# A change to a kernel

A Trainium2 kernel in Tile. Each change is traced through the code before it is run; then its result is given, and at the end why.

## The inputs

From the reference program:

~~~python
D_MODEL = 1024
BATCH = 1
SEQ = 256
DEPTH = 2
HEAD_DIM = 64
N_RWKV_HEADS = 8
D_RWKV = N_RWKV_HEADS * HEAD_DIM
N_DIFF_HEADS = 4
D_DIFF = N_DIFF_HEADS * 2 * HEAD_DIM
DECAY_LORA = 64
AAA_LORA = 64
GATE_LORA = 128
RWKV_COLS = 3 * D_RWKV + DECAY_LORA + AAA_LORA + GATE_LORA
AB_COLS = RWKV_COLS + 3 * D_DIFF
RWKV_GN_EPS = 64e-5
ROPE_THETA = 500000.0
ROPE_DIM = HEAD_DIM // 4
Q_BLOCK = 128
CHUNK = 128
GMLP_GROUPS = 8
D_GMLP = D_MODEL
D_FF = 2816
CONV_W = 3
N_AB = (DEPTH + 1) // 2
N_C = DEPTH // 2
DEEPNORM_ALPHA = (2 * DEPTH) ** 0.25
DEEPNORM_BETA = (8 * DEPTH) ** -0.25
GRID_W = 64
CTX_LEN = 256
EPS = 1e-6
NEG_BIG = -1e30
LB_FLOOR = 1e-30
N_BRANCH = 3
BRANCH_WIDTH = D_MODEL // 2
FOURIER_GROUPS = 4
FOURIER_WIDTH = BRANCH_WIDTH
FOURIER_GROUP_DIM = FOURIER_WIDTH // FOURIER_GROUPS
ATTN_HEADS = BRANCH_WIDTH // HEAD_DIM
ATTN_KV_HEADS = ATTN_HEADS // 4
ATTN_WIDTH = ATTN_HEADS * HEAD_DIM
KV_WIDTH = ATTN_KV_HEADS * HEAD_DIM
WINDOW = 128
BLOCK = 128
def setup_inputs(seed=0):
    out = dict(first_inputs(seed))
    for name, value in second_inputs(seed + 1).items():
        if name != "x":
            out[name + "_2"] = value
    return out
def setup_inputs(seed=0):
    import zlib
    import numpy as np
    out = dict(_drawn_inputs(seed))
    spreads = {}
    factors = {'ab_w2': 8.0,
     'ab_k_k': 8.0,
     'ab_k_a': 7.64,
     'ab_lnx_g': 7.168,
     'ab_lnx_b': 8.0,
     'ab_lam_q1': 4.671,
     'ab_lam_k1': 7.075,
     'ab_lam_q2': 4.602,
     'ab_lam_k2': 6.369,
     'ab_subln_g': 5.317,
     'c_b_in': 8.0,
     'c_ln_g': 6.485,
     'c_ln_b': 8.0,
     'c_b_s': 4.903,
     'ln1_b': 3.574,
     'ffn_conv_b': 8.0,
     'ln2_b': 3.637,
     'ctx_2': 3.973,
     'norm1_g_2': 8.0,
     'norm2_g_2': 4.62,
     'q_norm_g_2': 8.0,
     'k_norm_g_2': 8.0,
     'attn_sink_2': 8.0,
     'hgrn_lb_logits_2': 8.0,
     'hgrn_norm_g_2': 8.0}
    for name, (base, spread) in spreads.items():
        noise = np.random.default_rng([zlib.crc32(name.encode()), seed]).standard_normal(out[name].shape)
        drawn = base * np.exp(spread * noise) if base else spread * noise
        out[name] = __import__('jax').numpy.asarray(drawn.astype(out[name].dtype))
    for name, factor in factors.items():
        out[name] = (out[name] * factor).astype(out[name].dtype)
    return out
~~~

## The kernel

This version passes the check below. Parts that the changes do not touch are left out, as marked.

~~~python
import math
from contextlib import ExitStack
import numpy as np
import concourse.bass as bass
import concourse.tile as tile
from concourse import mybir
F32 = mybir.dt.float32
F32R = mybir.dt.float32r
U8 = mybir.dt.uint8
AF = mybir.ActivationFunctionType
ALU = mybir.AluOpType
AX = mybir.AxisListType
PSUM = bass.MemoryType.PSUM
D = 1024
S = 256
KC = D // 128
D_FF = 2816
FC = D_FF // 128
FF_GROUPS = ((0, 8), (8, 8), (16, 6))
ALPHA = math.sqrt(2.0)
NEG = -1e30
QPERM = (0, 4, 1, 5, 2, 6, 3, 7)
DECAY_C = -0.5 * math.exp(-0.5)
COLS = (
# ... lines 25 to 34 left out
COL_AT = {}
# ... lines 36 to 39 left out
NCOLS = _o
ROWS = [("lnx_g", 512), ("lnx_b", 512), ("subln", 128), ("lam", 256)]
ROWS2 = [("qn0", 64), ("qn1", 64), ("kn0", 64), ("kn1", 64), ("sink0", 8), ("sink1", 8)]
ROWS3 = [("c_b_v", 1024), ("c_b_s", 1024)]
def _offs(rows):
    at, o = {}, 0
    for n, c in rows:
        at[n] = (o, c)
        o += c
    return at, o
ROW_AT, NROWS = _offs(ROWS)
ROW2_AT, NROWS2 = _offs(ROWS2)
ROW3_AT, NROWS3 = _offs(ROWS3)
def _pack_b(w):
    k, n = w.shape
    return np.ascontiguousarray(
        w.reshape(k // 128, 128, n // 128, 128).transpose(2, 1, 0, 3)
    ).reshape(n // 128, 128, k)
def _pack_a(w):
    k, n = w.shape
    return np.ascontiguousarray(
        w.reshape(k // 512, 4, 128, n // 256, 256).transpose(3, 0, 2, 1, 4)
    ).reshape(n // 256 * (k // 512), 128, 1024)
def _pack_c(w):
    k, n = w.shape
    return np.ascontiguousarray(
        w.reshape(k // 256, 2, 128, n // 512, 512).transpose(3, 0, 2, 1, 4)
    ).reshape(n // 512 * (k // 256), 128, 1024)
def _col(v):
    return np.asarray(v).reshape(-1, 128).T
# ... lines 70 to 194 left out
class Kern:
    def __init__(self, tc, A, out, es, upto=None, dbg=None):
# ... lines 197 to 201 left out
        mk = lambda n, b, **k: es.enter_context(tc.tile_pool(name=n, bufs=b, **k))
# ... lines 203 to 211 left out
    def tt(self, out, a, b, op, eng=None):
        (eng or self.dve).tensor_tensor(out, a, b, op)
    def mul(self, out, a, b, eng=None):
        (eng or self.dve).tensor_tensor(out, a, b, ALU.mult)
    def add(self, out, a, b, eng=None):
        (eng or self.dve).tensor_tensor(out, a, b, ALU.add)
    def sub(self, out, a, b, eng=None):
        (eng or self.dve).tensor_tensor(out, a, b, ALU.subtract)
    def ts(self, out, a, s1, s2=None, op0=ALU.mult, op1=ALU.add, eng=None):
        if s2 is None:
            (eng or self.dve).tensor_scalar(out, a, s1, None, op0)
        else:
            (eng or self.dve).tensor_scalar(out, a, s1, s2, op0, op1)
    def stt(self, out, a, s, b, op0, op1):
        self.dve.scalar_tensor_tensor(out, a, s, b, op0, op1)
    def fn(self, out, a, f, bias=0.0, scale=1.0, **k):
        self.act.activation(out, a, f, bias=bias, scale=scale, **k)
    def psum(self, pool, name):
        return pool.tile([128, 512], F32, name=name, tag=pool.name if hasattr(pool, "name") else name)
    def pmm(self):
        return self.pm.tile([128, 512], F32, name="mm")
    def pss(self):
        return self.pS.tile([128, 512], F32, name="ss")
    def pst(self):
        return self.pT.tile([128, 512], F32, name="st")
    def psf(self):
        return self.pF.tile([128, 512], F32, name="sf")
    def col(self, name, i=0, n=1):
        o, c = COL_AT[name]
        return self.cols[:, o + i:o + i + n]
    def mm(self, out, lhsT, rhs, start=True, stop=True, **k):
        return self.pe.matmul(out, lhsT, rhs, start=start, stop=stop, **k)
    def run_after(self, first, calls):
        for call in calls:
            with self.tc.high_priority():
                nxt = call()
            self.tc.add_manual_dep(
                nxt.ins, first.ins.name,
                mybir.DependencyInfo(mybir.DependencyClass.NoSync, mybir.DependencyReason.DATA), reason="mm_run")
            first = nxt
    def mm_run(self, calls):
        self.run_after(self.mm(*calls[0][:3], **calls[0][3]),
                       [lambda c=c: self.mm(*c[:3], **c[3]) for c in calls[1:]])
    def tr(self, out, in_):
        p = in_.shape[0]
        return self.pe.transpose(out, in_, self.ident[:p, :p])
    def rsqrt(self, out, v, eps):
        if eps:
            self.pool.tensor_scalar(out, v, eps, None, ALU.add)
        self.pool.tensor_tensor(out, out, self.mhalf.to_broadcast(list(out.shape)), ALU.pow)
    def dump(self, name, ap):
        if name in self.dbg:
            self.nc.sync.dma_start(self.dbg[name], ap)
    def consts(self):
        nc, A, cp = self.nc, self.A, self.cp
        dq = nc.gpsimd
        def ld(name, src, shape, dt=F32, q=None):
            t = cp.tile(shape, dt, name=name)
            (q or dq).dma_start(t, src)
            return t
        self.cols = ld("cols", A["cols"], [128, NCOLS])
        self.ident = ld("ident", A["k_ident"], [128, 128])
# ... lines 274 to 276 left out
        self.mhalf = cp.tile([128, 1], F32, name="mhalf")
        self.pool.memset(self.mhalf, -0.5)
        self.ones = cp.tile([128, 128], F32, name="ones")
        self.pool.memset(self.ones, 1.0)
        self.q4 = ld("q4", A["k_q4"], [128, 1])
    def wload(self, ap, n=1024, pool=None, eng=None):
        raw = self.wr.tile([128, 1024], F32, name="wraw")
        self.nc.sync.dma_start(raw[:, :n], ap)
        hi = (pool or self.wh).tile([128, 1024], F32R, name="whi")
        lo = (pool or self.wl).tile([128, 1024], F32R, name="wlo")
        self.split(hi[:, :n], lo[:, :n], raw[:, :n], eng)
        return hi, lo
    def split(self, hi, lo, src, eng=None):
        self.act.copy(hi, src)
        self.sub(lo, src, hi.bitcast(F32), eng)
    def w_stat(self, out, hi, lo, xh, xl, nk, start=True, stop=True, k0=0):
        for k in range(nk):
            wh, wl = hi[:, k * 128:(k + 1) * 128], lo[:, k * 128:(k + 1) * 128]
            a, b = xh[:, k0 + k], xl[:, k0 + k]
            self.mm(out, wh, a, start=start and k == 0, stop=False)
            self.mm(out, wh, b, start=False, stop=False)
            self.mm(out, wl, a, start=False, stop=stop and k == nk - 1)
    def w_stat_steps(self, out, hi, lo, xh, xl, nk):
        for k in range(0, nk, 2):
            self.w_stat(out, hi[:, k * 128:], lo[:, k * 128:], xh, xl, 2, k == 0, k == nk - 2, k)
            yield
    def w_stat_k(self, items, xh, xl, nk=KC):
        for k in range(nk):
            for out, hi, lo, first in items:
                wh, wl = hi[:, k * 128:(k + 1) * 128], lo[:, k * 128:(k + 1) * 128]
                a, b = xh[:, k], xl[:, k]
                self.mm(out, wh, a, start=first and k == 0, stop=False, skip_group_check=True)
                self.mm(out, wh, b, start=False, stop=False, skip_group_check=True)
                self.mm(out, wl, a, start=False, stop=k == nk - 1, skip_group_check=True)
    def w_mov(self, outs, hi, lo, xh, xl, nk, ncol, toks, first, last, k0=0):
        for i, t in enumerate(toks):
            for k in range(nk):
                wh, wl = hi[:, k * ncol:(k + 1) * ncol], lo[:, k * ncol:(k + 1) * ncol]
                a, b = xh[:, k0 + k, t * 128:(t + 1) * 128], xl[:, k0 + k, t * 128:(t + 1) * 128]
                self.mm(outs[i], a, wh, start=first and i % 2 == 0 and k == 0, stop=False, skip_group_check=True)
                self.mm(outs[i], a, wl, start=False, stop=False, skip_group_check=True)
                self.mm(outs[i], b, wh, start=False, stop=last and k == nk - 1, skip_group_check=True)
    def w_wide(self, out, hi, lo, xh, xl, k0, t, first, last):
        for k in range(2):
            wh, wl = hi[:, k * 512:(k + 1) * 512], lo[:, k * 512:(k + 1) * 512]
            a, b = (x[:, k0 + k, t * 128:(t + 1) * 128] for x in (xh, xl))
            self.mm(out, a, wh, start=first and k == 0, stop=False)
            self.mm(out, a, wl, start=False, stop=False)
            self.mm(out, b, wh, start=False, stop=last and k == 1)
    def wide_gemm(self, w, cb, xh, xl):
        banks = [self.pmm(), self.pmm()]
        for kk in range(4):
            hi, lo = self.wload(w[cb * 4 + kk])
            for t in range(2):
                self.w_wide(banks[t], hi, lo, xh, xl, 2 * kk, t, kk == 0, kk == 3)
        return banks
    def nat_gemm(self, w, cb, xh, xl, toks, nh=2):
        banks = [self.pmm() for _ in range(len(toks) // 2)]
        outs = [banks[i // 2][:, (i % 2) * 256:(i % 2) * 256 + 256] for i in range(len(toks))]
        for h in range(nh):
            hi, lo = self.wload(w[cb * nh + h])
            self.w_mov(outs, hi, lo, xh, xl, 4, 256, toks, h == 0, h == nh - 1, k0=4 * h)
        return [b.rearrange("p (t c) -> p t c", t=2) for b in banks]
    def first_block(self):
        tc, nc, A = self.tc, self.nc, self.A
        with ExitStack() as es:
            mk = lambda n, b: es.enter_context(tc.tile_pool(name=n, bufs=b))
# ... lines 344 to 346 left out
            z = fz.tile([128, 2 * D], F32, name="z")
            xh = self.fx.tile([128, KC, S], F32R, name="xh")
            xl = self.fx.tile([128, KC, S], F32R, name="xl")
            with tc.tile_pool(name="xt", bufs=1) as xp:
                xraw = xp.tile([128, KC * S], F32, name="xraw")
# ... lines 352 to 361 left out
            yh, yl, late = self.mix0(xh, xl, head, fz.tile([128, 512], F32, name="y1"))
# ... lines 363 to 365 left out
            self.hw = self.hw_es.enter_context(tc.tile_pool(name="hw", bufs=2, side="right"))
# ... lines 367 to 371 left out
            with tc.tile_pool(name="gy", bufs=1) as yp:
# ... lines 373 to 380 left out
    def norm_rows(self, i):
        rows = self.lr.tile([128, 2, D], F32, name="lrow")
        self.nc.sync.dma_start(rows.rearrange("p a c -> p (a c)"),
                                 self.A["lnrows"][i:i + 1].partition_broadcast(128))
        return rows
# ... lines 386 to 402 left out
    def z_add(self, z, cb, t, ps, scale):
        zs = z[:, t * D + cb * 512:t * D + cb * 512 + 512]
        self.stt(zs, zs, scale, ps, ALU.mult, ALU.add)
    def layer_norm(self, z, nm, l, rows, final=None):
# ... lines 407 to 413 left out
        for t in range(2):
            st = lp.tile([128, 2, 6], F32, name=f"st{t}")
            mv = lp.tile([128, 2], F32, name=f"mv{t}")
            rs = lp.tile([128, 1], F32, name=f"rs{t}")
# ... lines 418 to 428 left out
        if not final:
            xh = self.fx.tile([128, KC, S], F32R, name="xh")
            xl = self.fx.tile([128, KC, S], F32R, name="xl")
        for k in range(KC):
# ... lines 433 to 438 left out
            xf = lp.tile([128, S], F32, name="xf", bufs=3)
# ... lines 440 to 453 left out
    def do_later(self, n):
        for _ in range(min(n, len(self.later))):
            self.later.pop(0)()
    def conv_ffn(self, l, xh, xl, z, hook):
        A = self.A
        with ExitStack() as es:
            mk = lambda n, b: es.enter_context(self.tc.tile_pool(name=n, bufs=b))
            hp, gp = mk("ffh", 2), mk("ffg", 2)
            for c0, n in FF_GROUPS:
                hh = hp.tile([128, 8, S], F32R, name="hh")
                hl = hp.tile([128, 8, S], F32R, name="hl")
                for cp in range(n // 2):
# ... lines 466 to 476 left out
                    gt = gp.tile([128, 2, S + 2], F32, name="gt")
                    self.pool.memset(gt[:, :, 0:2], 0.0)
                    self.act.copy(gt[:, :, 2:], banks[0].rearrange("p (j t) -> p j t", j=2))
                    cv = gp.tile([128, 2, S], F32, name="cv")
# ... lines 481 to 486 left out
                    th = gp.tile([128, 2, S], F32, name="th")
# ... lines 488 to 513 left out
    def gmlp(self, yp, xh, xl):
        A, nc = self.A, self.nc
        with ExitStack() as es:
            mk = lambda n, b: es.enter_context(self.tc.tile_pool(name=n, bufs=b))
            gp, rp, tp = mk("gm", 1), mk("gr", 1), mk("gt", 2)
            wst = gp.tile([128, 8, 128], F32, name="wst")
            nc.sync.dma_start(wst, A["w_s"].rearrange("p (g t) -> p g t", g=8))
            triu = gp.tile([128, 128], F32, name="triu")
            nc.sync.dma_start(triu, A["k_triu"])
            rows = gp.tile([128, NROWS3], F32, name="rows3")
            nc.sync.dma_start(rows, A["rows3"].partition_broadcast(128))
            bv, bs = rows[:, :1024], rows[:, 1024:].rearrange("p (g t) -> p g t", g=8)
            v = gp.tile([128, 2, D], F32, name="v")
            uT = gp.tile([128, KC, S], F32, name="uT")
# ... lines 528 to 534 left out
            st = rp.tile([128, 2, 2, 6], F32, name="st")
            mv = rp.tile([128, 2, 2], F32, name="mv")
            rs = rp.tile([128, 2], F32, name="rs")
# ... lines 538 to 559 left out
            yh = yp.tile([128, KC, S], F32R, name="yh")
            yl = yp.tile([128, KC, S], F32R, name="yl")
            def mix(kp):
                ps = self.pst()
                m = tp.tile([128, 2, 2, 128], F32, name="m")
# ... lines 565 to 584 left out
    def shift_mix(self, pool, bank, chunks, tag):
        n = len(chunks)
        pr = pool.tile([128, 2, S + 1], F32, name="pr")
        self.pool.memset(pr[:, :, 0:1], 0.0)
        self.act.copy(pr[:, :n, 1:], bank.rearrange("p (j t) -> p j t", j=2)[:, :n])
        d = pool.tile([128, 2, S], F32, name="d")
        self.sub(d[:, :n], pr[:, :n, 0:S], pr[:, :n, 1:])
        xs = pool.tile([128, 2, S], F32, name=tag)
        for j, c in enumerate(chunks):
            self.stt(xs[:, j], d[:, j], self.col("mu", c), pr[:, j, 1:], ALU.mult, ALU.add)
        return xs
    def mix0(self, xh, xl, head, y1):
        A, nc, tc = self.A, self.nc, self.tc
        with ExitStack() as es:
            mk = lambda n, b, e=es: e.enter_context(tc.tile_pool(name=n, bufs=b))
            wk = mk("wk", 1)
            rows = wk.tile([128, NROWS], F32, name="rows")
            row = lambda n: rows[:, ROW_AT[n][0]:ROW_AT[n][0] + ROW_AT[n][1]]
            wmask = wk.tile([128, 512], F32, name="wmask")
            wlev = wk.tile([128, 6, 64], F32, name="wlev")
            ident2 = wk.tile([128, 64], F32, name="ident2")
            rope = wk.tile([128, 2, 2, 8], F32, name="rope")
            reset = wk.tile([128, S], F32, name="reset")
            self.pool.memset(reset, 1.0)
            self.pool.memset(reset.rearrange("p (c t) -> p c t", t=64)[:, :, 0:1], 0.0)
            hc = wk.tile([128, 4, 4], F32, name="hc")
# ... lines 611 to 614 left out
            ar = wk.tile([128, 4, 2, 256], F32, name="ar")
            bt = wk.tile([128, 4, S], F32, name="bt")
            kt = wk.tile([128, 4, S], F32, name="kt")
            vn = wk.tile([128, 2, 512], F32, name="vn")
            bn = wk.tile([128, 2, 512], F32, name="bn")
            kn = wk.tile([128, 2, 512], F32, name="kn")
            gn = wk.tile([128, 2, 512], F32, name="gn")
            pend = wk.tile([128, 4, 4], F32, name="pend")
            bon = wk.tile([128, 2, 8], F32, name="bon")
            wr = A["w_rwkv"]
            def proj(chunks, tiles=(None, None)):
                ps = self.pmm()
                for j, c in enumerate(chunks):
                    hi, lo = tiles[j] or self.wload(wr[c])
                    self.w_stat(ps[:, j * 256:(j + 1) * 256], hi, lo, xh, xl, KC)
                return ps
            df = mk("df", 1)
            qT = df.tile([128, 4, S], F32, name="qT")
            kT = df.tile([128, 4, S], F32, name="kT")
            vd = df.tile([128, 2, 512], F32, name="vd")
            with ExitStack() as es2:
# ... lines 636 to 638 left out
                wlora = p1.tile([128, 512], F32, name="wlora")
                nc.sync.dma_start(wlora, A["w_lora"])
                wg2 = p1.tile([128, 512], F32, name="wg2")
                nc.sync.dma_start(wg2, A["w_g2"])
                xsl = self.shift_mix(p1, proj((12, 13), head), (12, 13), "xsl")
                lt = p1.tile([128, 2, S], F32, name="lt")
# ... lines 645 to 651 left out
                for j in range(4):
# ... lines 653 to 658 left out
                    thw = pp.tile([128, S], F32, name="thw")
                    tha = pp.tile([128, S], F32, name="tha")
# ... lines 661 to 663 left out
                    G = pp.tile([128, S], F32, name="G")
                    self.dve.tensor_tensor_scan(G, reset, thw, 0.0, ALU.mult, ALU.add)
                    P = pp.tile([128, 4, 65], F32, name="P")
                    self.pool.memset(P[:, :, 0:1], 1.0)
                    self.fn(P[:, :, 1:65], G.rearrange("p (c t) -> p c t", t=64), AF.Exp)
                    Pi = pp.tile([128, S], F32, name="Pi")
                    self.fn(Pi, G, AF.Exp, scale=-1.0)
                    self.pool.tensor_copy(pend[:, j], P[:, :, 64])
                    kk = pp.tile([128, S], F32, name="kk")
                    self.ts(kk, k, self.col("k_k", j))
                    sq = pp.tile([128, S], F32, name="sq")
# ... lines 675 to 678 left out
                    rk = pp.tile([128, 4], F32, name="rk")
                    self.ts(rk, ps[:, 0:4], 1e-24, op0=ALU.max)
                    self.rsqrt(rk, rk, 0.0)
                    rb = pp.tile([128, 4, 64], F32, name="rb")
# ... lines 683 to 738 left out
            self.yh = self.fx.tile([128, KC, S], F32R, name="xh")
            self.yl = self.fx.tile([128, KC, S], F32R, name="xl")
# ... lines 741 to 745 left out
    def wkv(self, es, side, ar, bt, kt, vn, bn, kn, gn, pend, bon, wmask, wlev, ident2, row, y1):
        mk = lambda n, b: es.enter_context(self.tc.tile_pool(name=n, bufs=b))
        mp, qp = mk("wm", 16), mk("wq", 1)
        inv = ExitStack()
        tp = inv.enter_context(self.tc.tile_pool(name="wt", bufs=2))
        ap_ = inv.enter_context(self.tc.tile_pool(name="wa", bufs=1))
        Ms = [[], []]
        Q = [[None, None], [None, None]]
# ... lines 754 to 758 left out
        def each(f):
            calls = [lambda i=i, e=e: f(i, e) for i in range(4) for e in es_]
            self.run_after(calls[0](), calls[1:])
        turn = 0
        for t, g in groups:
            m0 = ap_.tile([128, 4, 64], F32, name=f"m0{t}{g}")
            for jj, j in enumerate((2 * g, 2 * g + 1)):
# ... lines 766 to 771 left out
                for i, ps in enumerate(banks):
                    for e in es_:
                        self.act.copy(m0[e, 2 * jj + i], ps[e, e])
                    m = mp.tile([128, 3, 128], F32, name="M")
                    self.mul(m.rearrange("p a b -> p (a b)"), ps[:, 128:512], wmask[:, 128:512])
                    Ms[t].append(m)
            q = qp.tile([128, 4, 64], F32, name=f"Q{t}{g}")
# ... lines 779 to 781 left out
        for t, g in groups:
            pt_ = v4(self.pst())
            each(lambda i, e: self.mm(pt_[e, i], Q[t][g][e, i], self.ident[e, e]))
            T = ap_.tile([128, 4, 64], F32, name=f"T{t}{g}")
            self.act.copy(T, pt_)
            Ts[t][g] = T
        for lev in range(1, 6):
            for t, g in groups:
                q, T = Q[t][g], Ts[t][g]
                N = tp.tile([128, 4, 64], F32, name="N", bufs=3)
# ... lines 792 to 794 left out
                Z = tp.tile([128, 4, 64], F32, name="Z", bufs=3)
# ... lines 796 to 811 left out
        for t in range(2):
# ... lines 813 to 815 left out
            X0 = cp.tile([128, 512], F32, name="X0")
            self.act.copy(X0, ps)
            X0s.append(X0)
            Us.append(cp.tile([128, 512], F32, name="U"))
        states = []
        def step(t, c):
# ... lines 822 to 844 left out
            sn = cp.tile([128, 4, 64], F32, name="S", bufs=4)
# ... lines 846 to 852 left out
        def y_start(t):
            py = [self.pmm(), self.pmm()]
            for h in range(8):
                self.mm(py[h % 2][:, o64(h)], Ms[t][h][:, 2], vn[:, t, hv(h)], start=h < 2, stop=False,
                        skip_group_check=True)
            return py
        def y_mm(t, py):
            M, U = Ms[t], Us[t]
            for c in range(2):
                for h in range(8 if t or c else 0):
                    j, e = je(h)
                    self.mm(py[h % 2][64 * c:64 * c + 64, o64(h)], ar[e, j, t, 128 + 64 * c:192 + 64 * c],
                            states[2 * t + c - 1][e, j], start=False, stop=False, skip_group_check=True)
            for h in range(8):
                self.mm(py[h % 2][:, o64(h)], M[h][:, 0], U[:, hv(h)], start=False, stop=True, skip_group_check=True)
        def y_norm(t, py, y=None):
            if y is None:
                y = cp.tile([128, 512], F32, name="y", bufs=1)
            yv = y.rearrange("p (h v) -> p h v", h=8)
            b8 = lambda ap: ap.unsqueeze(2).to_broadcast([128, 8, 64])
            s8 = cp.tile([128, 8], F32, name="s8")
# ... lines 874 to 878 left out
            sq = cp.tile([128, 512], F32, name="sq")
# ... lines 880 to 901 left out
        py = y_start(0)
# ... lines 903 to 908 left out
        py = y_start(1)
# ... lines 910 to 914 left out
    def to_feat(self, y, c0, t):
        ps = self.pst()
        for i in range(4):
            self.tr(ps[:, i * 128:(i + 1) * 128], y[:, i * 128:(i + 1) * 128])
        pv = ps.rearrange("p (i t) -> p i t", i=4)
        h = self.yh[:, c0:c0 + 4, t * 128:(t + 1) * 128]
        self.act.copy(h, pv)
        self.sub(self.yl[:, c0:c0 + 4, t * 128:(t + 1) * 128], pv, h.bitcast(F32))
    def diff_proj(self, df, dq, xh, xl, rope, qT, kT, vd):
        A = self.A
        for i, dst in ((0, qT), (1, kT)):
            n = dq.tile([128, 2, 512], F32, name="qn")
# ... lines 927 to 933 left out
            tmp = dq.tile([128, 4, 2, 8, 8], F32, name="tmp")
# ... lines 935 to 949 left out
    def diff_attn(self, da, d1, qT, kT, vd, row):
        lr = row("lam").rearrange("p (i d) -> p i d", d=64)
        lam = d1.tile([128, 2], F32, name="lam")
        lt = d1.tile([128, 2, 64], F32, name="ltmp")
# ... lines 954 to 956 left out
        nlam = d1.tile([128, 1], F32, name="nlam")
# ... lines 958 to 960 left out
        sg = d1.tile([128, 128], F32, name="sg")
        self.ts(sg, row("subln"), (1.0 - lam_init) * math.sqrt(128.0))
        def scores(t, h):
            nk = 128 * (t + 1)
            pv = [self.pmm(), self.pmm()]
            mx = da.tile([128, 2], F32, name="mx")
# ... lines 967 to 975 left out
            sm = da.tile([128, 2], F32, name="sm")
            E = da.tile([128, 2, S], F32, name="E")
# ... lines 978 to 981 left out
            at = da.tile([128, S], F32, name="at")
# ... lines 983 to 985 left out
        def values(t, h, at, po):
            nk = 128 * (t + 1)
            pt = self.pst()
            for k in range(t + 1):
                self.tr(pt[:, k * 128:(k + 1) * 128], at[:, k * 128:(k + 1) * 128])
            aT = da.tile([128, S], F32, name="aT")
            self.act.copy(aT[:, :nk], pt[:, :nk])
            for k in range(t + 1):
                self.mm(po[:, h * 128:(h + 1) * 128], aT[:, k * 128:(k + 1) * 128],
                        vd[:, k, h * 128:(h + 1) * 128], start=k == 0, stop=k == t)
        def finish(t, po):
            o = da.tile([128, 4, 128], F32, name="o", bufs=1)
            ss = da.tile([128, 4], F32, name="ssq")
            for h in range(4):
                self.fn(o[:, h], po[:, h * 128:(h + 1) * 128], AF.Square, accum_out=ss[:, h:h + 1])
            self.rsqrt(ss, ss, 128 * 1e-5)
            self.mul(o, po.rearrange("p (h d) -> p h d", h=4), ss.unsqueeze(2).to_broadcast([128, 4, 128]))
            self.mul(o, o, sg.unsqueeze(1).to_broadcast([128, 4, 128]))
            self.dump(f"yd{t}", o)
            return lambda: self.to_feat(o.rearrange("p h d -> p (h d)"), 4, t)
# ... lines 1006 to 1022 left out
    def modulation_setup(self):
        cp = self.cp
        c2 = cp.tile([128, KC, 2], F32, name="c2")
        t2 = cp.tile([128, KC, 2], F32, name="t2")
        self.pool.tensor_copy(c2[:, :, 0], self.col("c", 0, 8))
        self.pool.tensor_copy(c2[:, :, 1], self.col("c_ctx", 0, 8))
        self.fn(t2, c2, AF.Tanh, scale=0.5)
        self.ts(t2, t2, 0.5, 0.5)
        self.cs = cp.tile([128, KC, 32], F32, name="cs")
        self.pool.memset(self.cs, 0.0)
        self.mul(self.cs[:, :, 0:2], c2, t2)
        self.modT = [cp.tile([128, 48, 2], F32, name=f"mod{l}") for l in (0, 1)]
    def fill(self, n):
        while n and self.fillers:
            try:
                next(self.fillers[0])
                n -= 1
            except StopIteration:
                self.fillers.pop(0)
    def modulation(self, l, quads):
        for qd in quads:
            ps = self.psf()
            for k in range(KC):
                raws = []
                for i in range(2):
                    raw = self.wr.tile([128, 1024], F32, name="wraw")
# ... lines 1049 to 1055 left out
            m4 = self.wr.tile([128, 1024], F32, name="wraw")[:, :512]
# ... lines 1057 to 1066 left out
    def second_setup(self):
        A, nc = self.A, self.nc
        mk = lambda n, b: self.es.enter_context(self.tc.tile_pool(name=n, bufs=b, side="right"))
        cp = mk("c2", 1)
        self.X = cp.tile([128, KC, 2 * S], F32, name="X")
        self.hh = cp.tile([128, KC, 2 * S], F32R, name="hh2")
        self.hl = cp.tile([128, KC, 2 * S], F32R, name="hl2")
        def ld(name, src, shape, dt=F32):
            t = cp.tile(shape, dt, name=name)
            nc.sync.dma_start(t, src)
            return t
# ... lines 1078 to 1083 left out
        self.hmask = cp.tile([128, 7, 128], U8, name="hmask")
        with self.tc.tile_pool(name="hm", bufs=1, side="right") as hp:
            hm = hp.tile([128, 7, 128], F32, name="hm")
# ... lines 1087 to 1089 left out
        self.g1 = cp.tile([128, 2, KC, 2], F32, name="g1")
# ... lines 1091 to 1096 left out
    def lower_bounds(self, cp):
        l0, l1 = self.col("lb0", 0, 8), self.col("lb1", 0, 8)
        e = cp.tile([128, 2, 8], F32, name="lbe")
        m = cp.tile([128, 8], F32, name="lbm")
# ... lines 1101 to 1106 left out
        p = cp.tile([128, 2, 8], F32, name="lbp")
        self.mul(p, e, m.unsqueeze(1).to_broadcast([128, 2, 8]))
        lb = cp.tile([128, 2, 8], F32, name="lb")
# ... lines 1110 to 1112 left out
        co = cp.tile([128, 4, 2, 8], F32, name="lbc")
# ... lines 1114 to 1120 left out
    def norm_pool(self):
        return self.tc.tile_pool(name="an", bufs=2, side="right")
    def ss_new(self):
        self.ssb, self.ssq, self.ss_open = self.pst(), [], set()
    def ss_chunk(self, ap, k, s):
        sl = slice(s * S, s * S + S)
        sq = ap.tile([128, S], F32, name=f"sq{s}", bufs=4)
# ... lines 1128 to 1138 left out
    def norm_half(self, ap, l, n, s):
        mod, o, sl = self.modT[l], 24 * (n - 1), slice(s * S, s * S + S)
        A = ap.tile([128, KC], F32, name="A")
        self.stt(A, mod[:, o + 8:o + 16, s], 1.0, self.col(f"n{n}g{l}", 0, 8), ALU.add, ALU.mult)
        part = ap.tile([128, S], F32, name="v")
# ... lines 1144 to 1147 left out
        rs = ap.tile([128, 2], F32, name="rs")
# ... lines 1149 to 1151 left out
        for t in range(2):
            dg = ap.tile([128, 128], F32, name="dg")
            self.ts(dg, self.ident, rs[:, t:t + 1])
            self.mm(bc[:, t * 128:(t + 1) * 128], self.ones, dg)
        for k in range(KC):
            v = ap.tile([128, S], F32, name="v")
            f = ap.tile([128, S], F32, name="f")
# ... lines 1159 to 1168 left out
    def head_gemm(self, banks, tiles, T, x_first=True):
        halves = range(T // S) if x_first else reversed(range(T // S))
        for s in halves:
            sl = slice(s * S, s * S + S)
            self.w_stat_k([(b[:, sl], hi, lo, True) for b, (hi, lo) in zip(banks, tiles)],
                          self.hh[:, :, sl], self.hl[:, :, sl])
    def head_load(self, w):
        self.head_es = ExitStack()
        pool = self.head_es.enter_context(self.tc.tile_pool(name="hw", bufs=2, side="right"))
        return lambda: [self.wload(w[c], pool=pool if c < 2 else None) for c in range(3)]
    def res_chunks(self, l, m, T, w, xh, xl, gate, norm=None, head=None, out=None):
        halves = [slice(s * S, s * S + S) for s in range(T // S)]
        tail = 3 if norm and T > S else 0
        def res(c, ps, s):
            sl = halves[s]
            self.stt(self.X[:, c, sl], ps[:, sl], gate(c, s), self.X[:, c, sl], ALU.mult, ALU.add)
            if norm:
                self.ss_chunk(ap, c, s)
            if out and c in (3, 6, 7):
                self.store(out, *{3: (0, 4), 6: (4, 3), 7: (7, 1)}[c])
        with ExitStack() as es:
# ... lines 1190 to 1210 left out
            for s in range(len(halves)):
                sl = halves[s]
                for c, (hi, lo), ps in todo:
                    self.w_stat(ps[:, sl], hi, lo, xh[:, :, sl], xl[:, :, sl], KC)
# ... lines 1215 to 1219 left out
    def layer(self, l, head=None):
        tc, A = self.tc, self.A
        T = 2 * S if l == 0 else S
        ns, nt = T // S, T // 128
        self.ts(self.g1[:, l], self.modT[l][:, 16:24], 0.5)
        mk = lambda e, n, b, **k: e.enter_context(tc.tile_pool(name=n, bufs=b, **k))
        hh, hl = self.hh, self.hl
        with ExitStack() as es:
# ... lines 1228 to 1230 left out
            brA = [bp.tile([128, 4, T], F32R, name=f"brA{p}") for p in "hl"]
            es4 = ExitStack()
            vp = mk(es4, "vp", 1)
            brB = [vp.tile([128, 4, T], F32R, name=f"brB{p}") for p in "hl"]
            vn = vp.tile([128, 4, 512], F32, name="vn")
# ... lines 1236 to 1239 left out
            with ExitStack() as es1:
                right = mk(es1, "fo1", 1, side="right"), mk(es1, "fob", 2, side="right")
                with ExitStack() as es2:
# ... lines 1243 to 1249 left out
                    for t in range(4):
                        for _ in range(ns):
                            next(fo)
                        next(at)
                    next(fo, None)
                    es1.close()
                    acc = mk(es3, "acc", 1, side="right").tile([128, KC, T], F32, name="acc")
                    side = self.merge(l, 0, T, brA, acc, tgp)
                    steps = 0
                    for _ in at:
                        for _ in range(2 // ns):
                            next(side, None)
                        steps += 1
# ... lines 1263 to 1266 left out
            brA = [bp.tile([128, 4, T], F32R, name=f"brA{p}") for p in "hl"]
# ... lines 1268 to 1271 left out
            mx = [mp.tile([128, KC, T], F32R, name=f"m{p}") for p in "hl"]
# ... lines 1273 to 1277 left out
        with ExitStack() as es:
            up, rp = mk(es, "ff", 2), mk(es, "fr", 2)
            for g in range(4):
                uh = up.tile([128, KC, T], F32R, name="uh")
                ul = up.tile([128, KC, T], F32R, name="ul")
                def act(c, ps):
                    r = rp.tile([128, T], F32, name="r")
                    q = rp.tile([128, T], F32, name="q", bufs=1)
                    self.fn(r, ps[:, :T], AF.Relu)
                    self.mul(q, r, r)
                    self.fn(uh[:, c], r, AF.Square)
                    self.sub(ul[:, c], q, uh[:, c].bitcast(F32))
# ... lines 1290 to 1297 left out
                for c in range(c0, KC):
# ... lines 1299 to 1301 left out
                    act(c, ps)
                last = g == 3 and l == 0
                tiles = self.res_chunks(l, 5, T, A[f"w_ff2{l}"][g * 8:g * 8 + 8], uh, ul,
                                        lambda c, s: self.modT[l][:, 40 + c, s:s + 1],
                                        *(((1, 1), self.head_load(A["w_gate1"])) if last else ()),
                                        out=mk(es, "ot", 2) if g == 3 and l == 1 else None)
        return tiles
    def gates_head(self, l, T, tgp, tiles):
        banks = [self.pmm() for _ in range(3)]
        self.head_gemm(banks, tiles, T, l == 1)
        self.first_gates = []
        for b in banks:
            tg = tgp.tile([128, T], F32, name="tg")
            self.fn(tg, b[:, :T], AF.Tanh, scale=0.5)
            self.first_gates.append(tg)
    def attention(self, l, T, es, br):
        A, nt, tc = self.A, T // 128, self.tc
        hh, hl = self.hh, self.hl
        row = lambda n: self.rows2[:, ROW2_AT[n][0]:ROW2_AT[n][0] + ROW2_AT[n][1]]
        mk = lambda n, b: es.enter_context(tc.tile_pool(name=n, bufs=b))
        a1, ab = mk("at1", 1), mk("atb", 2)
        gq = a1.tile([128, 2, 64], F32, name="gq")
        self.ts(gq[:, 0], row(f"qn{l}"), 0.125 * 8.0)
        self.ts(gq[:, 1], row(f"kn{l}"), 8.0)
        va = a1.tile([128, 4, 128], F32, name="va")
        CS = a1.tile([128, 2, 2, 2, 64], F32, name="CS")
        sw = gq.rearrange("p i (a b d) -> p i a b d", a=2, b=2)
        for i in range(2):
            g2 = gq[:, i].unsqueeze(1).to_broadcast([128, 2, 64])
            self.mul(CS[:, i, 0], self.rope2[:, 0], g2)
            for t in range(2):
# ... lines 1333 to 1336 left out
        qk = a1.tile([128, 4, 640], F32, name="qk")
# ... lines 1338 to 1341 left out
        for cb in range(2):
            for s, ps in enumerate(self.nat_gemm(A[f"w_q{l}"], cb, hh, hl, tuple(range(nt)))):
                self.act.copy(qk[:, 2 * s:2 * s + 2, cb * 256:(cb + 1) * 256], ps)
        yield
        qT = a1.tile([128, 4, T], F32, name="qT")
        kT = a1.tile([128, 512], F32, name="kT")
        pk = self.pss()
        for t in range(4):
            o = 0 if t < nt else 8
            src = qk[:, t, o * 64:].rearrange("p (h d) -> p h d", d=64)
            n = 10 - o
            sq = ab.tile([128, 4 * S], F32, name=f"PT{t % 2}", bufs=1)[:, 0:640].rearrange("p (h d) -> p h d", d=64)
            ss = ab.tile([128, 10], F32, name="ssq")
            self.fn(sq[:, :n], src, AF.Square)
            self.dve.tensor_reduce(ss[:, :n], sq[:, :n], AX.X, ALU.add)
            self.rsqrt(ss[:, :n], ss[:, :n], 64e-6)
            self.mul(src, src, ss[:, :n].unsqueeze(2).to_broadcast([128, n, 64]))
            for i, (h0, h1) in enumerate(((0, 8), (8, 10))):
                if h0 < o:
# ... lines 1361 to 1363 left out
                if t >= 2:
                    self.mul(u, u, gq[:, i].unsqueeze(1).to_broadcast([128, nh, 64]))
                    continue
                w = sq[:, h0:h1]
                bc = lambda ap: ap.unsqueeze(1).to_broadcast([128, nh, 64])
                u5 = u.rearrange("p h (a b d) -> p h a b d", a=2, b=2)
                w5 = w.rearrange("p h (a b d) -> p h a b d", a=2, b=2)
# ... lines 1371 to 1374 left out
                self.add(u, u, w)
            if t < nt:
                ps = self.pst()
                for j in range(4):
# ... lines 1379 to 1385 left out
        for s in range(T // S):
            kc = range(4) if s == 0 else range(2, 4)
            k0 = kc[0] * 128
            nk = 512 - k0
            for j in range(4):
                PT = [ab.tile([128, 4, S], F32, name=f"PT{e}", bufs=1) for e in range(2)]
                for qt in range(2):
                    banks = [self.pss(), self.pss()]
                    calls = []
                    for e in (1, 0):
                        r = slice(64 * e, 64 * e + 64)
                        q = qT[r, j, s * S + qt * 128:s * S + qt * 128 + 128]
                        calls.append((banks[e][:, :nk], q, kT[r, k0:], dict(start=True, stop=s == 1)))
                    self.mm_run(calls)
                    for e, ps in enumerate(banks):
                        if s == 0:
                            c = (1 - qt) * 128
                            self.mm(ps[:, c:c + 128], self.ident, self.causal if qt == 0 else self.lower,
                                    start=False, stop=True)
                        m = ab.tile([128, 4], F32, name="m")
                        sk = sink[:, 2 * j + e:2 * j + e + 1]
                        self.dve.tensor_reduce(m[:, 0:1], ps[:, :nk], AX.X, ALU.max)
                        self.ts(m[:, 0:1], m[:, 0:1], sk, -1.0, ALU.max, ALU.mult)
                        E = ab.tile([128, 512], F32, name="E")
                        self.fn(E[:, :nk], ps[:, :nk], AF.Exp, bias=m[:, 0:1], accum_out=m[:, 1:2])
                        self.fn(m[:, 2:3], sk, AF.Exp, bias=m[:, 0:1])
                        self.add(m[:, 1:2], m[:, 1:2], m[:, 2:3])
                        self.dve.reciprocal(m[:, 3:4], m[:, 1:2])
                        self.ts(E[:, :nk], E[:, :nk], m[:, 3:4])
                        pt = self.pst()
                        for i, k in enumerate(kc):
                            self.tr(pt[:, i * 128:(i + 1) * 128], E[:, i * 128:(i + 1) * 128])
                        dst = PT[e][:, kc[0]:, qt * 128:(qt + 1) * 128]
                        src = pt[:, :nk].rearrange("p (k q) -> p k q", q=128)
                        if e == 0:
                            self.act.copy(dst, src)
                        else:
                            self.dve.tensor_copy(dst, src)
                        if qt + e < 2:
                            yield
                po = self.pst()
                calls = []
                for k in kc:
                    for e in (1, 0):
                        r = slice(64 * e, 64 * e + 64)
                        calls.append((po[r, 0:S], va[:, k, r], PT[e][:, k], dict(start=k == kc[0], stop=k == 3)))
                self.mm_run(calls)
                sl = slice(s * S, s * S + S)
                self.act.copy(br[0][:, j, sl], po[:, 0:S])
                self.sub(br[1][:, j, sl], po[:, 0:S], br[0][:, j, sl].bitcast(F32))
                yield
    def fourier(self, l, T, f1, fb, br):
        A, nt = self.A, T // 128
        a = f1.tile([128, nt, 512], F32, name="a")
        for cb in range(2):
            for s, ps in enumerate(self.nat_gemm(A[f"w_four{l}"], cb, self.hh, self.hl, tuple(range(nt)))):
                self.act.copy(a[:, 2 * s:2 * s + 2, cb * 256:(cb + 1) * 256], ps)
        yield
        for s in range(T // S):
            for g in range(4):
# ... lines 1446 to 1449 left out
                pc = fb.tile([128, S], F32, name="pc")
# ... lines 1451 to 1454 left out
                w = fb.tile([128, 127], F32, name="w")
                self.act.copy(w, ps[:, 256:383])
                y = fb.tile([128, S], F32, name="y")
                self.dve.tensor_copy(y[:, 0:129:128], ps[:, 0:129:128])
                self.sub(y[:, 1:128], ps[:, 1:128], w)
                self.add(y[:, 129:256][:, ::-1], ps[:, 1:128], w)
                sl = slice(s * S, s * S + S)
                self.split(br[0][:, g, sl], br[1][:, g, sl], y)
                yield
    def hgrn(self, l, T, es, br, vn, side):
        A, nt, ns = self.A, T // 128, T // S
        hh, hl = self.hh, self.hl
        xt = (hh[:, :, :T], hl[:, :, :T])
        mk = lambda n, b: es.enter_context(self.tc.tile_pool(name=n, bufs=b))
        h1, hb = mk("h1", 1), mk("hb", 1)
        def parity(tl, s, o, n, B):
            return bass.AP(tl.tensor, tl.offset + s * 2 * S + o,
                           [list(tl.ap[0]), [2 * B, n // (2 * B)], [S + B, 2], [1, B]])
        hg = h1.tile([128, 1], F32, name="hg")
        self.ts(hg, self.col(f"hg{l}"), 0.5 * math.sqrt(128.0))
        sv = lambda ap: ap.rearrange("p (s t) -> p s t", t=S)
        def project(h, o):
            new = lambda n, shape, b=2 if l else 1: hb.tile(shape, F32, name=n, bufs=b)
            F, KT = new("F", [128, 2, 512]), new("KT", [128, 2, 2, S])
            for d in range(2):
# ... lines 1480 to 1482 left out
                th = hb.tile([128, 512], F32, name="th", bufs=2)
# ... lines 1484 to 1486 left out
                self.ts(KT[:, :, d], sv(th), co(2), co(3))
            QT, q2, ks = new("QT", [128, ns, 2, S]), new("q2", [128, T]), new("ks", [128, T])
            hi, lo = self.wload(A[f"w_h{l}"][3 * h + 2])
            ps = self.pmm()
            yield from self.w_stat_steps(ps[:, :T], hi, lo, *xt, KC)
            th = hb.tile([128, 512], F32, name="th", bufs=2)
            self.fn(th[:, :T], ps[:, :T], AF.Tanh, scale=0.5)
            self.stt(q2, th[:, :T], 1.0, ps[:, :T], ALU.add, ALU.mult)
            self.add(sv(ks), KT[:, :ns, 0], KT[:, :ns, 1], self.pool)
            for d in range(2):
                self.mul(QT[:, :, 1 - d], sv(q2), sv(F[:, d, :T]))
            sg = new("sg", [128, T], 2)
            hi, lo = self.wload(A[f"w_gh{l}"][h])
# ... lines 1500 to 1502 left out
            self.stt(sg, sg, 1.0, ps[:, :T], ALU.add, ALU.mult)
            o.extend((F, KT, QT, q2, ks, sg))
        def ahead(n):
            for _ in range(n):
                next(work, None)
        cur = []
        work = project(0, cur)
        for h in range(4):
            for _ in work:
                pass
            F, KT, QT, q2, ks, sg = cur
            cur = []
            work = project(h + 1, cur) if h < 3 else iter(())
            At = hb.tile([128, nt, 128], F32, name="At")
            Ax = hb.tile([128, ns, 2, 128], F32, name="Ax")
            tk = lambda t: slice(t * 128, t * 128 + 128)
            ps = self.pss()
            pv = ps.rearrange("p (t c) -> p t c", c=128)[:, :nt]
            for t in range(nt):
                self.mm(pv[:, t], ks[:, tk(t)], q2[:, tk(t)])
            self.mul(At, pv, self.ident.unsqueeze(1).to_broadcast([128, nt, 128]))
            Ft = F
            for lev in range(8):
                B = 1 << lev
# ... lines 1527 to 1529 left out
                if lev < 7:
                    Fn = hb.tile([128, 2, 2 * n], F32, name=f"F{n}")
                    self.mul(Fn.rearrange("p d (s n) -> p d s n", s=2), fv[:, :, :, :, 0], fv[:, :, :, :, 1], self.pool)
                    Ft = Fn
                for s in range(2):
                    if s < ns:
                        ps = self.pss()
                        pv = ps[:, 0:S].rearrange("p (t c) -> p t c", c=128)
                        if lev < 7:
                            kc = hb.tile([128, S], F32, name="kc", bufs=2)
                            self.act.copy(kc.rearrange("p (n two b) -> p n two b", two=2, b=B), parity(KT, s, 0, S, B))
                            for t in range(2):
                                self.mm(pv[:, t], kc[:, t * 128:(t + 1) * 128], parity(QT, s, t * 128, 128, B))
                        else:
                            for c in range(2):
                                self.mm(pv[:, c], KT[:, s, c, c * 128:c * 128 + 128],
                                        QT[:, s, 1 - c, 128 - c * 128:256 - c * 128])
                    m = S // B
                    for K, c in ((KT, 0), (QT, 1))[:2 if s < ns else 1]:
                        kv = parity(K, s, 0, S, B)
                        o = s * m + 1 + c * 2 * m
                        f = bass.AP(Fc.tensor, Fc.offset + o, [list(Fc.ap[0]), [2, n], [-2 * m - 1 if c else 2 * m - 1, 2]])
                        self.mul(kv, kv, f.unsqueeze(3).to_broadcast(list(kv.shape)), self.pool if s >= ns else None)
                    if s < ns and lev < 7:
                        self.dve.copy_predicated(
                            At[:, 2 * s:2 * s + 2], self.hmask[:, lev].unsqueeze(1).to_broadcast([128, 2, 128]), pv)
                    elif s < ns:
                        self.act.copy(Ax[:, s], pv)
                    if l:
                        next(work, None)
                    if s and lev in (1, 3, 5, 6, 7):
                        self.fill(1)
                    else:
# ... lines 1563 to 1566 left out
            kn = hb.tile([128, 4, 128], F32, name="kn")
            self.act.copy(kn, ps.rearrange("p (i k) -> p i k", i=4))
            hv = slice(h * 128, h * 128 + 128)
            ps = self.pst()
            for d in range(2):
# ... lines 1572 to 1574 left out
            st = hb.tile([128, 2, 128], F32, name="st")
            self.act.copy(st, ps[:, 0:256].rearrange("p (d v) -> p d v", d=2))
            po = self.pst()
            for t in range(nt):
                s, i = t // 2, t % 2
                o = po[:, t * 128:(t + 1) * 128]
                self.mm(o, At[:, t], vn[:, t, hv], start=True, stop=False)
                self.mm(o, Ax[:, s, 1 - i], vn[:, 2 * s + 1 - i, hv], start=False, stop=s == 1)
                if s == 0:
                    for d in range(2):
                        self.mm(o, QT[:, 0, 1 - d, i * 128:i * 128 + 128], st[:, d], start=False, stop=d == 1)
            on = q2.rearrange("p (t v) -> p t v", t=nt)
            ss = hb.tile([128, 4], F32, name="ss4")
            pv = po.rearrange("p (t c) -> p t c", c=128)[:, :nt]
            for t in range(nt):
                self.fn(on[:, t], pv[:, t], AF.Square, accum_out=ss[:, t:t + 1])
            self.rsqrt(ss[:, :nt], ss[:, :nt], 512e-6)
            ahead(4)
            self.mul(on, pv, ss[:, :nt].unsqueeze(2).to_broadcast([128, nt, 128]))
            ps = self.pst()
            for t in range(nt):
                self.tr(ps[:, t * 128:(t + 1) * 128], on[:, t])
            self.stt(sg, ps[:, :T], hg, sg, ALU.mult, ALU.mult)
# ... lines 1598 to 1600 left out
    def merge(self, l, n, T, br, acc, tgp, mx=None):
        A = self.A
        for c in range(KC):
            if n == 0 and c < len(self.first_gates):
                tg = self.first_gates[c]
            else:
# ... lines 1607 to 1609 left out
                tg = tgp.tile([128, T], F32, name="tg")
# ... lines 1611 to 1623 left out
    def store(self, op, k0, n):
        o = op.tile([128, 2, 512], F32, name="o")[:, :, :n * 128]
        for t in range(2):
            ps = self.pst()
            for k in range(n):
                self.tr(ps[:, k * 128:(k + 1) * 128], self.X[:, k0 + k, t * 128:(t + 1) * 128])
            if t:
                self.act.copy(o[:, t], ps[:, :n * 128])
            else:
                self.dve.tensor_copy(o[:, t], ps[:, :n * 128])
        self.nc.sync.dma_start(
            self.out[0].rearrange("(t p) c -> p t c", p=128)[:, :, k0 * 128:(k0 + n) * 128], o)
    def second_block(self):
        head = None
        for l in range(2):
            if l:
                self.fill(-1)
            head = self.layer(l, head)
            self.dump(f"xl{l}", self.X[:, :, 0:S])
            if self.upto == f"layer{l}":
                return
    def run(self):
        self.first_block()
        self.dump("X", self.X[:, :, 0:S])
        self.second_block()
def build(tc, A, out, upto=None, dbg=None):
    with ExitStack() as es:
        k = Kern(tc, A, out, es, upto, dbg)
        k.run()
def kernel(**inputs):
    import concourse.bacc as bacc
    from concourse.bass_utils import run_bass_kernel_spmd
    arrays = _pack(inputs)
    nc = bacc.Bacc("TRN2", target_bir_lowering=False, num_devices=1)
    A = {n: nc.dram_tensor("in_" + n, a.shape, mybir.dt.from_np(a.dtype), kind="ExternalInput").ap()
         for n, a in arrays.items()}
    out = nc.dram_tensor("out_0", (1, S, D), F32, kind="ExternalOutput").ap()
    with tile.TileContext(nc) as tc:
        build(tc, A, out)
    r = run_bass_kernel_spmd(nc, [{"in_" + n: a for n, a in arrays.items()}], core_ids=[0])
    return r.results[0]["out_0"]
~~~

## The check

Each version is built for the chip and then run in the instruction-level simulator with its race detector on. The run must end, and the outputs must be finite and agree with the reference within bounds. A version can fail by a data race, a semaphore race, a deadlock, NaN or inf, wrong values, a read of memory that it has not written, or a refusal by the build. The simulator fills memory that was never written with NaN and refuses most reads of bytes that still belong to an earlier tile. Tile gives a tile its slot at its first write; tiles of one tag take their slots in the order in which the code first writes them, while other ready work may be reordered; a deadlock over slots is found when the kernel is built.

## Change 1, to the kernel above

~~~diff
--- before.py
+++ after.py
@@ -1518,9 +1518,10 @@
             tk = lambda t: slice(t * 128, t * 128 + 128)
             ps = self.pss()
             pv = ps.rearrange("p (t c) -> p t c", c=128)[:, :nt]
-            for t in range(nt):
-                self.mm(pv[:, t], ks[:, tk(t)], q2[:, tk(t)])
-            self.mul(At, pv, self.ident.unsqueeze(1).to_broadcast([128, nt, 128]))
+            halves = (slice(0, 64), slice(64, 128))
+            self.mm_run([(pv[e, t, e], ks[:, tk(t)][:, e], q2[:, tk(t)][:, e], {}) for t in range(nt) for e in halves])
+            for e in halves:
+                self.mul(At[e, :, e], pv[e, :, e], self.ident[e, e].unsqueeze(1).to_broadcast([64, nt, 64]))
             Ft = F
             for lev in range(8):
                 B = 1 << lev
@@ -1538,7 +1539,10 @@
                         if lev < 7:
                             kc = hb.tile([128, S], F32, name="kc", bufs=2)
                             self.act.copy(kc.rearrange("p (n two b) -> p n two b", two=2, b=B), parity(KT, s, 0, S, B))
-                            for t in range(2):
+                            if lev < 6:
+                                self.mm_run([(pv[e, t, e], kc[:, tk(t)][:, e], parity(QT, s, t * 128 + e.start, 64, B), {})
+                                             for t in range(2) for e in halves])
+                            for t in range(2 if lev == 6 else 0):
                                 self.mm(pv[:, t], kc[:, t * 128:(t + 1) * 128], parity(QT, s, t * 128, 128, B))
                         else:
                             for c in range(2):
@@ -1550,10 +1554,14 @@
                         o = s * m + 1 + c * 2 * m
                         f = bass.AP(Fc.tensor, Fc.offset + o, [list(Fc.ap[0]), [2, n], [-2 * m - 1 if c else 2 * m - 1, 2]])
                         self.mul(kv, kv, f.unsqueeze(3).to_broadcast(list(kv.shape)), self.pool if s >= ns else None)
-                    if s < ns and lev < 7:
+                    for e in halves if s < ns and lev < 6 else ():
+                        self.dve.copy_predicated(
+                            At[e, 2 * s:2 * s + 2, e], self.hmask[e, lev, e].unsqueeze(1).to_broadcast([64, 2, 64]),
+                            pv[e, :, e])
+                    if s < ns and lev == 6:
                         self.dve.copy_predicated(
                             At[:, 2 * s:2 * s + 2], self.hmask[:, lev].unsqueeze(1).to_broadcast([128, 2, 128]), pv)
-                    elif s < ns:
+                    elif s < ns and lev == 7:
                         self.act.copy(Ax[:, s], pv)
                     if l:
                         next(work, None)
~~~

### Trace

1. The hunks, in the diff's order.
- Hunk 1: the `ks`/`q2` matmuls are split into two 64×64 diagonal blocks per `t`, written to `pv[e, t, e]` in one `pss()` bank through `mm_run`. The `mul` into `At` now writes only `At[e, :, e]`, with `self.ident[e, e]`. New name: `halves`.
- Hunk 2: for `lev < 6` the level matmuls are split the same way, with `parity(QT, s, t * 128 + e.start, 64, B)` as the moving operand. The full matmul remains for `lev == 6`.
- Hunk 3: `copy_predicated` goes per half for `lev < 6` and stays full width for `lev == 6`. The `Ax` copy is now conditioned on `lev == 7`.
- No pool, tag or tile is added or resized.

2. Shapes of hunk 1. `pv` is [128, nt, 128], with nt = 4 for l = 0 and 2 for l = 1. `ks[:, tk(t)][:, e]` is [128, 64] stationary, so K = 128 and M = 64. The moving operand `q2[:, tk(t)][:, e]` is [128, 64]. The output `pv[e, t, e]` starts at partition 0 or 64, at columns t·128 + 0..63 or t·128 + 64..127. The Trainium skill ("TensorE: Matmul & The Clock Gate") states that the output's start partition, one of 0/32/64/96, is the column tile. Both 0 and 64 qualify.

3. Do the two halves collide in the bank? Both operands start at partition 0 and span 128, so every call uses the same rows of the array. Only the column tile differs. The Trainium skill ("PSUM — Partial Sum Buffer") allows different column tiles into one bank on disjoint partitions, and forbids only different row tiles. Half 0 writes partitions 0–63 and half 1 writes 64–127, so no conflict arises.

4. The written-bits. The `{}` leaves the defaults `start=True, stop=True` on every call.
- Call (t=0, e=0) clears quadrants 0–1 and overwrites columns 0–63.
- Call (t=0, e=1) clears quadrants 2–3 and writes columns 64–127.
- Call (t=3, e=1) writes columns 448–511.

Each start clears bits, not data, and nothing accumulates afterwards. The earlier blocks stay readable.

5. `mm_run` chains each call to its predecessor with a NoSync edge, in list order. The chain is linear and adds no slot request. Its predecessor work (`ks`, `q2`, `kc`) does not depend on it. No cycle is formed.

6. The hunk 1 `mul`. For e = 64..127, `pv[e, :, e]` is in PSUM and `self.ident[e, e]` is in SBUF, both starting at partition 64. The output `At[e, :, e]` starts there too. That is one PSUM input on VectorE, which is legal. It reads only the blocks that step 4 wrote. After both calls, `At` holds partitions 0–63 × columns 0–63 and partitions 64–127 × columns 64–127 of each `t`. The removed line, `self.mul(At, pv, self.ident...)`, wrote all 128 × nt × 128 elements, with zeros off the diagonal. The off-diagonal blocks have now lost that write.

7. `parity` with n = 64. The dims are `[2B, 64 // (2B)], [S + B, 2], [1, B]`.
- lev 0, B = 1: counts 32·2·1 = 64.
- lev 3, B = 8: 4·2·8 = 64.
- lev 5, B = 32: 1·2·32 = 64.

For e = 64.. the offset is t·128 + 64. In the old 128-wide pattern, column 64 began at outer index 64/(2B), which is offset 2B·64/(2B) = 64. The two patterns agree. At lev 6, B = 64 would give count 0, and that level keeps the 128 form. The largest offset at lev 5, s = 1, t = 1, e = 64 is 512 + 192 + 288 + 31 = 1023. That lies inside `QT`'s 2·2·256 = 1024 elements for ns = 2.

8. The hunk 3 branches. For s < ns, `lev < 6` takes the half copies, `lev == 6` the full copy and `lev == 7` the `Ax` copy. For s ≥ ns the conditional yields `()` and both `if` tests fail, as before. In the half copy the mask `self.hmask[e, lev, e]`, the output and `pv[e, :, e]` share a start partition. The read covers [64, 2, 64], exactly what hunk 2 wrote. At lev 6 all of `pv[:, 0:2]` is written by the two full matmuls before the full read.

9. Who writes the off-diagonal blocks of `At`? `At = hb.tile([128, nt, 128], F32, name="At")` is a fresh tile per head, in pool `hb` with one buffer. Levels 0–5 write `At[e, 2s:2s+2, e]` only. Level 7 writes `Ax`. That leaves level 6:
`copy_predicated(At[:, 2 * s:2 * s + 2], self.hmask[:, lev]..., pv)`.
This is the first instruction to name those bytes, and it is predicated. It stores where the mask is set and keeps the prior contents elsewhere.

10. Does the level 6 mask cover both off-diagonal blocks in full? The lines that fill `hmask` are left out (second_setup), so the printed structure has to answer. At B = 64, `kc` columns 0–63 come from `KT[:, s, 0]` and columns 64–127 from `KT[:, s, 1]` shifted by B. The moving operand takes slot 0 of `QT` for columns 0–63 and slot 1 for columns 64–127. Because `QT[:, :, 1 - d]` holds direction d, the pairs are:
- keys 0–63 (direction 0) meet queries 64–127 (slot 1, direction 0);
- keys 64–127 (direction 1) meet queries 0–63 (slot 0, direction 1).

Both off-diagonal blocks are therefore valid same-direction products, and the diagonal blocks are mixed and must be masked. No other level can supply a pair that straddles position 64 within a 128 tile. At lower levels a valid pair lies within a 2B ≤ 64 block. The passing result needs those pairs, so the level 6 mask is set on all 2·64·64 off-diagonal entries. After level 6 every element of `At` holds a stored value, and the values equal those of the old code.

11. Does the predicated copy itself read its destination? An instruction that keeps unselected elements is a read-modify-write of its whole destination pattern when it is simulated as a select. The pattern at level 6 spans all 128 columns of 128 partitions. For h = 0 its off-diagonal bytes still belong to whatever tile held that space before `hb` opened. For h = 1..3 they belong to the previous head's `At` in the same single slot. The simulator refuses most reads of bytes that still belong to an earlier tile. Whether `copy_predicated` counts its destination as an input, the Trainium skill does not say. Its operand list does separate it from a plain copy. In the old code every predicated copy met a fully written `At`, so the case is new with this change.

12. The final reader, `self.mm(o, At[:, t], vn[:, t, hv], ...)`, reads all 128 columns after level 6. By step 10 all of them were stored under the current `At`. That holds if the masked store marks the bytes as written.

13. Weighing. Shapes, banks, written-bits, offsets and values all close in steps 2–10. No stale value survives into the output, so NaN or wrong values are not expected. The one open point is step 11. On the chip's semantics a predicated copy only writes selected elements, and here it selects every unwritten one. The riskiest new access is the level 6 copy over half-written `At`. It is closed by the mask `self.hmask[:, lev]` at `lev == 6`, which covers both off-diagonal blocks before the matmul reads `At[:, t]`. The forecast is a pass. A refused read of stale bytes at that copy is the main alternative.

Verdict before the run: it passes the check (chance of passing: 62 in 100).

### Result

The version passed the check. It also gave the right result on a Trainium2 chip.

## Why change 1 passed

A near version read memory that it had not written, or went out of bounds:

~~~text
RuntimeError: Attempt to read data for psum tensor ss_10399 (id: 420) accessed memory that's potentially conflicting with
  - ss_9699 (line 234, 
~~~

From that version to this one:

~~~diff
--- before.py
+++ after.py
@@ -1519,8 +1519,8 @@
             ps = self.pss()
             pv = ps.rearrange("p (t c) -> p t c", c=128)[:, :nt]
-            for t in range(nt):
-                self.mm_run([(pv[32 * i:32 * i + 32, t, 32 * i:32 * i + 32], ks[:, t * 128 + 32 * i:t * 128 + 32 * i + 32],
-                              q2[:, t * 128 + 32 * i:t * 128 + 32 * i + 32], {}) for i in range(4)])
-            self.mul(At, pv, self.ident.unsqueeze(1).to_broadcast([128, nt, 128]))
+            halves = (slice(0, 64), slice(64, 128))
+            self.mm_run([(pv[e, t, e], ks[:, tk(t)][:, e], q2[:, tk(t)][:, e], {}) for t in range(nt) for e in halves])
+            for e in halves:
+                self.mul(At[e, :, e], pv[e, :, e], self.ident[e, e].unsqueeze(1).to_broadcast([64, nt, 64]))
             Ft = F
             for lev in range(8):
@@ -1541,6 +1541,6 @@
                             self.act.copy(kc.rearrange("p (n two b) -> p n two b", two=2, b=B), parity(KT, s, 0, S, B))
                             if lev < 6:
-                                self.mm_run([(pv[o % 128:o % 128 + 64, o // 128, o % 128:o % 128 + 64],
-                                              kc[:, o:o + 64], parity(QT, s, o, 64, B), {}) for o in range(0, S, 64)])
+                                self.mm_run([(pv[e, t, e], kc[:, tk(t)][:, e], parity(QT, s, t * 128 + e.start, 64, B), {})
+                                             for t in range(2) for e in halves])
                             for t in range(2 if lev == 6 else 0):
                                 self.mm(pv[:, t], kc[:, t * 128:(t + 1) * 128], parity(QT, s, t * 128, 128, B))
@@ -1555,8 +1555,12 @@
                         f = bass.AP(Fc.tensor, Fc.offset + o, [list(Fc.ap[0]), [2, n], [-2 * m - 1 if c else 2 * m - 1, 2]])
                         self.mul(kv, kv, f.unsqueeze(3).to_broadcast(list(kv.shape)), self.pool if s >= ns else None)
-                    if s < ns and lev < 7:
+                    for e in halves if s < ns and lev < 6 else ():
+                        self.dve.copy_predicated(
+                            At[e, 2 * s:2 * s + 2, e], self.hmask[e, lev, e].unsqueeze(1).to_broadcast([64, 2, 64]),
+                            pv[e, :, e])
+                    if s < ns and lev == 6:
                         self.dve.copy_predicated(
                             At[:, 2 * s:2 * s + 2], self.hmask[:, lev].unsqueeze(1).to_broadcast([128, 2, 128]), pv)
-                    elif s < ns:
+                    elif s < ns and lev == 7:
                         self.act.copy(Ax[:, s], pv)
                     if l:
~~~

The split matmuls fill only the diagonal 64×64 blocks of a fresh `pss()` tile, so any full-width read of `pv` meets bytes that this tile never wrote. The check states the rule: the simulator refuses most reads of bytes that still belong to an earlier tile.

For the `ks`/`q2` product the near version wrote only 32×32 diagonal blocks, 4·32·32 = 4096 of 16384 elements per `t`, and kept `self.mul(At, pv, self.ident...)` over the whole of `pv`. The message names psum tensor `ss_10399` against `ss_9699`, and `pss()` creates the `ss` tiles. It names no instruction. The reader is likely that `mul`, the first full read in program order. The full-width `copy_predicated` for `lev < 7` had the same kind of gap at levels 0–5, where the matmuls wrote only the 64×64 diagonal blocks.

Two lines hold this version: `self.mul(At[e, :, e], pv[e, :, e], ...)` and the per-half `copy_predicated` reading `pv[e, :, e]` for `lev < 6`. Each reads exactly the blocks written. The full copy remains only at `lev == 6`, after two full matmuls. In the original kernel, full-width matmuls protected the full reads.

The narrowed `mul` leaves the off-diagonal blocks of `At` to the level 6 copy. The simulator accepted that, and the chip run gave the right result.

The trace in hindsight. Steps 6 and 8 decided it: each narrowed read "reads only the blocks" written. Step 13 ranked the level 6 copy into `At` riskiest and did not stress the PSUM reads that the near version broke.

Step 10 rested on left-out lines: the fill of `hmask` is not printed, and full coverage at level 6 was inferred. The right result supports it. Step 11 left open whether a predicated copy reads its destination; the simulator refused nothing there, which settles that doubt for this version. Step 4 holds for PSUM data; the chip result agrees.

To carry over. When a matmul is narrowed to sub-blocks of a fresh PSUM tile, list every reader of that tile and check that each is narrowed to the written blocks, even where an identity or a mask would discard the rest. Then check who still writes the parts of the destination that the narrowed reader no longer covers.
